# A change to a kernel

A Trainium2 kernel in raw Bass. Each change is traced through the code before it is run; then its result is given, and at the end why.

## The inputs

From the reference program:

~~~python
D_MODEL = 1024
BATCH = 1
SEQ = 256
DEPTH = 2
MEM_LEN = 256
NORM_EPS = 1e-6
SWA_Q_HEADS = 8
SWA_KV_HEADS = 2
SWA_HEAD_DIM = 64
SWA_WINDOW = 128
SWA_BLOCK = 128
ROPE_THETA = 150000.0
MOBA_HEADS = 8
MOBA_HEAD_DIM = 64
MOBA_BLOCK = 256
MOBA_TOPK = 3
MOBA_Q_CHUNK = 64
SSD_D_INNER = D_MODEL
SSD_HEAD_DIM = 64
SSD_HEADS = SSD_D_INNER // SSD_HEAD_DIM
SSD_GROUPS = 2
SSD_D_STATE = 128
SSD_CONV = 4
SSD_CHUNK = 128
DT_MIN = 0.001
DT_MAX = 0.1
X_HEADS = 4
X_HEAD_DIM = D_MODEL // X_HEADS
D_FF = 4 * D_MODEL
N_BRANCH = 3
SWA_Q_W = SWA_Q_HEADS * SWA_HEAD_DIM
SWA_KV_W = SWA_KV_HEADS * SWA_HEAD_DIM
MOBA_W = MOBA_HEADS * MOBA_HEAD_DIM
SSD_BC_W = SSD_GROUPS * SSD_D_STATE
SSD_XBC_W = SSD_D_INNER + 2 * SSD_BC_W
IN_SIZES = (SWA_Q_W, SWA_KV_W, SWA_KV_W, MOBA_W, MOBA_W, MOBA_W, SSD_D_INNER, SSD_XBC_W, SSD_HEADS)
D_IN_PROJ = sum(IN_SIZES)
kernel_name = 'hybrid_swa_moba_ssd_gated_block'
~~~

The reference program's inputs, by name, type and shape:

~~~text
x: float32 [1, 256, 1024]
mem: float32 [1, 256, 1024]
positions: int32 [1, 256]
norm_mix: float32 [2, 1024]
w_in: float32 [2, 1024, 4880]
w_gate: float32 [2, 1024, 3072]
b_gate: float32 [2, 3072]
swa_sinks: float32 [2, 8]
conv_w: float32 [2, 4, 1536]
conv_b: float32 [2, 1536]
dt_bias: float32 [2, 16]
a_log: float32 [2, 16]
d_skip: float32 [2, 16]
ssd_norm: float32 [2, 1024]
w_br_swa: float32 [2, 512, 1024]
w_br_moba: float32 [2, 512, 1024]
w_br_ssd: float32 [2, 1024, 1024]
w_mix_out: float32 [2, 1024, 1024]
norm_cross: float32 [2, 1024]
norm_mem: float32 [2, 1024]
w_cq: float32 [2, 1024, 1024]
w_ckv: float32 [2, 1024, 2048]
w_co: float32 [2, 1024, 1024]
norm_mlp: float32 [2, 1024]
w_up: float32 [2, 1024, 4096]
w_down: float32 [2, 4096, 1024]
final_norm: float32 [1024]
~~~

## The kernel

This version passes the check below. Parts that the changes do not touch are left out, as marked.

~~~python
import math
from contextlib import ExitStack
import numpy as np
import concourse.bass as bass
from concourse import mybir
F32 = mybir.dt.float32
F32R = mybir.dt.float32r
I32 = mybir.dt.int32
ALU = mybir.AluOpType
ACT = mybir.ActivationFunctionType
AX = mybir.AxisListType
P = 128
D = 1024
SEQ = 256
DEPTH = 2
KT = D // P
TT = SEQ // P
EPS = 1e-6
HD = 64
# ... lines 20 to 32 left out
PC_SSDN, PC_CONVW, PC_CONVB, PC_BGATE, PC_ROWS = 32, 40, 88, 100, 124
PC_DTB, PC_EXPA, PC_DSKIP, PC_SINK, PC_ALL = 124, 140, 156, 172, 180
RING = 3
def make_units():
    units = []
    def unit(kind, orient, weight, row, k_tiles, col, cols, act, index, part=0, first=True, last=True):
        units.append(dict(kind=kind, orient=orient, weight=weight, row=row, kt=k_tiles, col=col, cols=cols,
                          act=act, index=index, first=first, last=last, opens=len(units) - part))
    def stripe_b(kind, weight, col, cols, act, j, k_tiles=(4, 4)):
        for part, kt in enumerate(k_tiles):
# ... lines 43 to 77 left out
    def up(f):
# ... lines 79 to 90 left out
UNITS = make_units()
NU = len(UNITS)
assert NU % RING == 0
def first_of(kind, index=0):
    return next(u for u, w in enumerate(UNITS) if w["kind"] == kind and w["index"] == index)
U_QA, U_KVA, U_VB = (first_of(k) for k in ("qa", "kva", "vb"))
U_XBC = [first_of("xbc", j) for j in range(6)]
U_Z = [first_of("z", j) for j in range(2)]
U_SWA = U_KVA + 2
U_GATE, U_BRA, U_BRB, U_BRC, U_MIX = (first_of(k) for k in ("gate", "branch_a", "branch_b", "branch_c", "mix"))
U_KX, U_QX, U_VX, U_CO, U_UP = (first_of(k) for k in ("kx", "qx", "vx", "co", "up"))
# ... lines 102 to 109 left out
DT_SLOT = U_VB + 1
# ... lines 111 to 113 left out
NORM_TURN_SLOT = {1: U_MIX, 2: U_QX - 2}
# ... lines 115 to 117 left out
CROSS_SLOT0 = U_QX + 1
# ... lines 119 to 122 left out
CLOSINGS = [(3, 0, 0, 0), (7, 0, 1, 0), (11, 1, 0, 0), (15, 1, 1, 0),
            (17, 2, 0, 0), (19, 2, 0, 1), (21, 2, 1, 0), (23, 2, 1, 1)]
CLOSE_SLOT = [job_slot(c[0]) + 2 for c in CLOSINGS]
TURN_SLOT = [s + (2 if i < 3 else 1) for i, s in enumerate(CLOSE_SLOT)]
# ... lines 127 to 138 stand in the diff
    out = []
    if s == ACS_SLOT:
        out.append((YB_, ("acs",)))
    if s == CB_SLOT:
# ... lines 143 to 145 left out
    if s in XS_SLOTS:
        out += [(YB_, ("xs", XS_SLOTS.index(s), 0)), (SB_, ("xs", XS_SLOTS.index(s), 1))]
# ... lines 148 to 160 left out
    for i, (_, branch, tile, group) in enumerate(CLOSINGS):
# ... lines 162 to 166 left out
    for n in (1, 2):
        if s == NORM_TURN_SLOT[n]:
            out += [(SB_ + b, ("norm", n, b)) for b in range(4)]
# ... lines 170 to 189 left out
        for key in unit_banks(u, w):
# ... lines 191 to 197 left out
        for bank, key in slot_banks(u):
# ... lines 199 to 201 left out
class Signal:
    def __init__(self, sem, per_layer, credit=0):
        self.sem, self.per_layer, self.credit = sem, per_layer, credit
    def at(self, l, n):
        assert n + self.credit > 0
        return self.sem, l * self.per_layer + (n + self.credit)
class Steps:
    def __init__(self, eng, sem):
        self.eng, self.sem, self.n = eng, sem, 0
# ... lines 211 to 218 left out
def trunk(nc, a, out):
    ctx = ExitStack()
    with ctx:
        top = [-(-nc.sbuf_base // 64) * 64]
        def at(name, shape, dtype, offset):
            return nc.alloc_sbuf_tensor_at(name, shape, dtype, offset=offset)
# ... lines 225 to 235 left out
        x_sb = keep("x_sb", [P, TT, D])
        act_both = keep("act_both", [P, 2, KT, SEQ], F32R)
        act_hi, act_lo = act_both[:, 0], act_both[:, 1]
        r_a = region(8192)
        qk_tok = at("qk_tok", [P, TT, 768], F32, r_a)
        z_sb = at("z_sb", [P, TT, D], F32, r_a)
        mem_sb = at("mem_sb", [P, TT, D], F32, r_a)
# ... lines 243 to 246 left out
        xdt = at("xdt", [P, TT, D], F32, r_b)
        v_x = at("v_x", [P, TT, D], F32, r_b)
        r_c = region(16384)
        qkT_b = at("qkT_b", [P, 8, SEQ], F32, r_c)
        v_b = at("v_b", [P, TT, 512], F32, r_c + 8192)
        h_tok = at("h_tok", [P, TT, D], F32, r_c)
# ... lines 253 to 260 stand in the diff
        q_xT = at("q_xT", [P, KT, SEQ], F32, r_d)
        r_e = region(8192)
        yb_hi = at("yb_hi", [P, 4, SEQ], F32R, r_e)
        yb_lo = at("yb_lo", [P, 4, SEQ], F32R, r_e + 4096)
# ... lines 265 to 268 left out
        k_xT = at("k_xT", [P, KT, SEQ], F32, r_f)
        r_g = region(16384)
        g_sb = at("g_sb", [P, KT, SEQ], F32, r_g)
        mg_sb = at("mg_sb", [P, KT, SEQ], F32, r_g + 8192)
        o_hi = at("o_hi", [P, KT, SEQ], F32R, r_g)
        o_lo = at("o_lo", [P, KT, SEQ], F32R, r_g + 8192)
# ... lines 275 to 280 left out
        xdec = keep("xdec", [P, D])
        acsT = at("acsT", [SSD_HEADS, SEQ], F32, top[0] - 4 * D)
# ... lines 283 to 294 left out
        half = keep("half", [P, DEPTH, PC_ROWS])
# ... lines 296 to 308 left out
        mark_sb = keep("mark_sb", [P, 17])
# ... lines 310 to 323 left out
        def sem(name):
            return ctx.enter_context(nc.semaphore(name))
        loads = [2 if w["kind"] == "kva" else 1 for w in UNITS]
        raw_loaded = [Signal(sem(f"raw_loaded{i}"), 16 * sum(loads[i::RING])) for i in range(RING)]
# ... lines 328 to 361 left out
        decay_exp = Signal(sem("decay_exp"), 1)
        xdec_ready = Signal(sem("xdec_ready"), 1)
        ssd_y = Signal(sem("ssd_y"), 4)
        ssd_sq = Signal(sem("ssd_sq"), 4)
# ... lines 366 to 371 stand in the diff
        xmax_ready = Signal(sem("xmax_ready"), 4)
        xprobs = Signal(sem("xprobs"), 4, 1)
        xo_hi = Signal(sem("xo_hi"), 4)
        up_lo = Signal(sem("up_lo"), 16)
# ... lines 376 to 391 left out
        def bank(key):
            return psum[:, BANK_OF[key][0], :]
# ... lines 394 to 399 left out
        def is_read(l, key):
            b, k = BANK_OF[key]
            return bank_free[b], l * BANK_USES[b] + (k + 2)
# ... lines 403 to 415 left out
        def wait_read(eng, l, keys):
            last = {}
            for key in keys:
                b, k = BANK_OF[key]
                if b not in last or k > BANK_OF[last[b]][1]:
                    last[b] = key
            for key in last.values():
                eng.wait_ge(*is_read(l, key))
        def free(key):
            return bank_free[BANK_OF[key][0]]
# ... lines 426 to 428 left out
        for key, (b, k) in sorted(BANK_OF.items(), key=lambda kv: (kv[1][0], kv[1][1])):
# ... lines 430 to 436 left out
        inv = nc.inline_tensor(
            (np.float32(ROPE_THETA) ** (-np.arange(HD // 2, dtype=np.float32) / np.float32(HD // 2)))
            .astype(np.float32)[None, :], "rope_inverse_frequencies")
# ... lines 440 to 445 stand in the diff
            return ap.unsqueeze(2).to_broadcast([P, ap.shape[1], n])
        @block.sync
        def _(sp):
            for l in range(DEPTH):
                for u, w in enumerate(UNITS):
                    if u == U_BRC + 1:
                        sp.wait_ge(*ssd_y.at(l, 4))
                        sp.dma_start(mem_sb[:], a["mem"].rearrange("b (t p) d -> p (b t) d", p=P))\
# ... lines 454 to 474 left out
                    n = w["kt"] * w["cols"]
# ... lines 476 to 479 left out
                    dst = raw[:, u % RING, 0:n].rearrange("p (k n) -> p k n", n=w["cols"])
                    src = weights[w["weight"]][l, w["row"]:w["row"] + w["kt"] * P, :]
                    src = src.rearrange("(k p) n -> p k n", p=P)
# ... lines 483 to 485 left out
                    if l == 0 and u == 0:
                        sp.dma_start(dst[:, 0:2, :], src[:, 0:2, w["col"]:w["col"] + n]).then_inc(raw_first, 16)
# ... lines 488 to 503 left out
        def _(pool):
# ... lines 505 to 533 left out
            def norm(n, t0, t1, mean_made, made):
# ... lines 535 to 538 left out
            def weigh(l, n):
                _, c, q = job_of(n)
                if n == SSD_JOB0:
                    pool.wait_ge(*is_read(l, ("cb",)))
# ... lines 543 to 547 left out
            for l in range(DEPTH):
                for t in range(TT):
                    pool.wait_ge(*sq_done.at(l, t + 1))
                    norm(0, t, t + 1, pool_steps.at(l, t + 1), rstd_done.sem)
                pool.wait_ge(*decay_exp.at(l, 1))
                pool.wait_ge(*acs_stored.at(l, 16))
                pool.wait_ge(*is_read(l, ("xs", 1, 0)))
# ... lines 555 to 565 left out
                for n in (1, 2, 3):
                    pool.wait_ge(*sq_done.at(l, 2 * n + 2))
                    norm(n, 0, TT, pool_steps.at(l, 6 + n), rstd_done.sem)
# ... lines 569 to 577 left out
        def _(act):
            act.dma_start(rows[0:KT, :, :], a["norm_mix"].rearrange("l (k p) -> k l p", p=P)).then_inc(mix_loaded, 16)
# ... lines 580 to 588 left out
            def hi(l, u):
                w, slot = UNITS[u], u % RING
                n = w["kt"] * w["cols"]
                act.wait_ge(*raw_loaded[slot].at(l, 16 * sum(loads[slot:u + 1:RING])))
                act.wait_ge(*unit_done.at(l, prev_user(u) + 1))
                act.activation(w_hi[:, slot, 0:n], raw[:, slot, 0:n], ACT.Copy).then_inc(hi_ready.sem, 1)
# ... lines 595 to 598 left out
            def norm_gain_hi(l, n, banks=range(4)):
                dst = hm_hi if n == 1 else act_hi
                if n == 1:
                    act.wait_ge(*unit_done.at(l, U_MIX))
                if n == 2:
                    act.wait_ge(*unit_done.at(l, U_KX))
                for b in banks:
                    act.wait_ge(*is_full(l, ("norm", n, b)))
# ... lines 607 to 614 left out
                    for kk in range(2):
                        k = 2 * b + kk
                        ins = act.activation(dst[:, k, :], bank(("norm", n, b))[:, kk * SEQ:(kk + 1) * SEQ],
                                             ACT.Copy, scale=cols[:, l, PC_NORM[n] + k:PC_NORM[n] + k + 1])
                    ins.then_inc(norm_hi.sem, 1)
            def out_of_bank(l, key, dst, src=None):
                src = bank(key) if src is None else src
                act.activation(dst, src, ACT.Copy).then_inc(free(key), 1)
            def two(ap):
                return ap.rearrange("p (k n) -> p k n", n=SEQ)
            def evacuate(l, u):
                w, j = UNITS[u], UNITS[u]["index"]
                kind = w["kind"]
                if not w["last"] or kind in ("qa", "kva", "branch_a", "branch_b", "branch_c", "mix",
                                             "co", "down"):
                    return
                if kind == "xbc":
                    act.wait_ge(*conv_done.at(l, j + 1))
                    act.activation(tmp[:, 1, :], tmp[:, 0, :], ACT.Tanh).then_inc(conv_tanh.sem, 1)
                    return
                if kind == "up":
# ... lines 636 to 640 left out
                    for m in range(2):
                        ins = act.activation(tmp[:, j % 2, m * SEQ:(m + 1) * SEQ], bank((u, m))[:, SEQ:2 * SEQ],
                                             ACT.Copy)
                    ins.then_inc(up_lo.sem, 1)
                    act.wait_ge(*relu_sq.at(l, j + 1))
                    act.activation(relu_hi[:, (j // 2) % 2, 2 * (j % 2):2 * (j % 2) + 2, :], two(pT_sb[:, j % 2, :]),
# ... lines 647 to 653 stand in the diff
                elif kind == "qx":
                    out_of_bank(l, (u, 0), q_xT[:, 2 * j:2 * j + 2, :], two(bank((u, 0))))
                elif kind in ("vb", "vx"):
                    for t in range(TT if kind == "vb" else 1):
                        key = unit_bank(u, t)
                        dst = v_b[:, t, :] if kind == "vb" else v_x[:, t, 512 * j:512 * j + 512]
                        out_of_bank(l, key, dst)
                elif kind == "z":
                    act.wait_ge(*xbc_ready.at(l, 4 + j))
                    for t in range(TT):
                        if j == 1:
                            act.wait_ge(*is_read(l, unit_bank(U_Z[0], t)))
                        act.activation(tmp[:, t, :], bank(unit_bank(u, t)), ACT.Tanh, scale=0.5)\
                           .then_inc(z_tanh.sem, 1)
                elif kind == "gate":
                    branch, tile = w["col"] // D, (w["col"] % D) // P
                    if branch == 1:
                        act.wait_ge(*is_read(l, (U_BRA + 1, 1)))
                    if branch == 2:
                        act.wait_ge(*is_read(l, (U_BRB + 1, 1)))
                    for m in range(2):
                        b0 = PC_BGATE + branch * KT + tile + m
                        ins = act.activation(g_sb[:, tile + m, :], bank((u, 0))[:, m * SEQ:(m + 1) * SEQ],
                                             ACT.Tanh, bias=half[:, l, b0:b0 + 1], scale=0.5)
                    ins.then_inc(free((u, 0)), 1)
            def merged_hi(l, j):
                act.wait_ge(*mg_ready.at(l, j + 1))
                act.activation(act_hi[:, 2 * j:2 * j + 2, :], mg_sb[:, 2 * j:2 * j + 2, :], ACT.Copy, scale=0.5)\
# ... lines 682 to 709 left out
            def close_hi_part(l, i):
                _, branch, t, g = CLOSINGS[i]
                src = bank(("closeT", i))
                act.wait_ge(*is_full(l, ("closeT", i)))
                if branch < 2:
                    dst = (ya_hi, yb_hi)[branch]
# ... lines 716 to 720 left out
                for k in range(4):
                    c = PC_SSDN + 4 * g + k
                    ins = act.activation(yc_hi[:, 4 * g + k, t * P:(t + 1) * P], src[:, k * P:(k + 1) * P], ACT.Copy,
                                         scale=cols[:, l, c:c + 1])
                ins.then_inc(close_hi.sem, 1)
            def cross_exps(l, h):
# ... lines 727 to 730 left out
                for t in range(TT):
                    ins = act.activation(s_sb[:, h % 2, t * SEQ:(t + 1) * SEQ],
                                         bank(("xscore", h))[:, t * SEQ:(t + 1) * SEQ], ACT.Exp,
                                         bias=xmax[:, t:t + 1], scale=rstd[:, 2, t:t + 1],
                                         accum_out=xden[:, t:t + 1])
                ins.then_inc(free(("xscore", h)), 1)
# ... lines 737 to 740 left out
            def start(l):
# ... lines 742 to 748 left out
                act.activation(w_hi[:, 0, 0:1024], raw[:, 0, 0:1024], ACT.Copy).then_inc(hi_first.sem, 1)
                act.wait_ge(*raw_loaded[0].at(l, 16))
                act.activation(w_hi[:, 0, 1024:2048], raw[:, 0, 1024:2048], ACT.Copy).then_inc(hi_ready.sem, 1)
# ... lines 752 to 763 left out
                if l == 0:
                    act.wait_ge(cols_ready, 1)
                    act.activation(half[:], cols[:, :, 0:PC_ROWS], ACT.Copy, scale=0.5).then_inc(half_ready, 1)
# ... lines 767 to 769 left out
            for l in range(DEPTH):
                for u, w in enumerate(UNITS):
# ... lines 772 to 803 left out
                    if u in (U_CO + 2, U_CO + 3):
                        norm_gain_hi(l, 3, ((0, 1), (2, 3))[u - U_CO - 2])
                    evacuate(l, u)
                    if w["kind"] == "branch_c":
# ... lines 808 to 813 stand in the diff
                        act.activation(expa[:], cols[:, l, PC_EXPA:PC_DSKIP], ACT.Exp)\
                           .then_inc(a_exp.sem, 1)
                    exps(l, job_at(u))
                    if 0 <= h < X_HEADS:
# ... lines 818 to 833 left out
            upper = slice(512, D)
            for t in range(TT):
# ... lines 836 to 843 left out
                act.activation(h_tok[:, t, upper], h_tok[:, t, upper], ACT.Copy, scale=rstd[:, 4, t:t + 1])\
# ... lines 845 to 848 left out
        def _(pe):
            pe.wait_ge(ident_ready, 1)
            pe.wait_ge(mix_loaded, 16)
            pe.transpose(psum[:, 2, 0:KT], rows[0:KT, 0, :], ident[0:KT, 0:KT]).then_inc(mix_turned, 1)
            def rows_turn():
                pe.wait_ge(par_loaded, NPAR)
                pe.wait_ge(mix_cols, 1)
                for l in range(DEPTH):
# ... lines 857 to 863 stand in the diff
                w = UNITS[u]
                act, j = w["act"], w["index"]
                if act == "relu":
                    pe.wait_ge(*relu_l.at(l, 2 * (j // 2) + 2))
                elif act == "merged":
                    pe.wait_ge(*mg_lo.at(l, 2 if w["first"] else 4))
                elif u > 0 and UNITS[u - 1]["act"] == act and (u != U_CO + 1):
                    return
                elif act == "mem":
                    wait_read(pe, l, [("norm", 1, b) for b in range(4)])
                elif act in ("h", "hq", "hf"):
                    return
                elif act == "o":
                    wait_read(pe, l, [("xvalues", h) for h in ((0, 1) if w["first"] else (2, 3))])
                else:
                    pe.wait_ge(*is_read(l, ("closeT", {"y_swa": 1, "y_moba": 3, "y_ssd": 7}[act])))
            def unit(l, u, tiles=range(TT)):
                w, slot = UNITS[u], u % RING
                kt, n = w["kt"], w["cols"]
# ... lines 883 to 887 left out
                if u < 2:
                    pe.wait_ge(*is_read(l, ("norm", 0, 2 * tiles[0] + u)))
                turned = {U_QX: 2}.get(u)
                if w["first"]:
                    for t, key in enumerate(unit_banks(u, w)):
                        if w["orient"] == "A" or t in tiles:
                            pe.wait_ge(*is_free(l, key))
                if w["act"] == "relu":
                    a_hi, a_lo = relu_hi[:, (w["index"] // 2) % 2], relu_lo[:, (w["index"] // 2) % 2]
                else:
                    a_hi, a_lo = operands[w["act"]]
                m_hi = w_hi[:, slot, 0:kt * n].rearrange("p (k n) -> p k n", n=n)
                m_lo = w_lo[:, slot, 0:kt * n].rearrange("p (k n) -> p k n", n=n)
                k0 = w["row"] // P if w["act"] != "relu" else 0
                if w["kind"] == "up":
                    whole = range(kt)
                    pieces = ((0, whole[:4]), (1, whole[:4]), (0, whole[4:]), (1, whole[4:])) if u == U_UP else \
                        ((0, whole), (1, whole))
                    for i, (m, ks) in enumerate(pieces):
                        dst = bank(unit_bank(u, m))
                        if u == U_UP and i == 1:
                            norm_turn(l, 3, (2, 3))
                        for k in ks:
                            if u == U_UP and m == 0 and k % 2 == 0:
# ... lines 912 to 917 stand in the diff
                    for m in range(n // P):
                        if m == 1:
                            inner(l, u)
                        dst = bank(unit_banks(u, w)[m // 2])[:, (m % 2) * SEQ:(m % 2 + 1) * SEQ]
                        for k in range(kt):
                            if turned and m == 0 and k % 2 == 0:
                                pe.wait_ge(*is_read(l, ("norm", turned, k // 2)))
                            cs = slice(m * P, (m + 1) * P)
                            pe.matmul(dst, m_hi[:, k, cs], a_hi[:, k, :], start=k == 0, stop=False)
                            pe.matmul(dst, m_hi[:, k, cs], a_lo[:, k, :], start=False, stop=False)
                            ins = pe.matmul(dst, m_lo[:, k, cs], a_hi[:, k, :], start=False, stop=k == kt - 1)
                else:
                    for t in tiles:
                        if t == 1:
                            inner(l, u)
                        dst = bank(unit_bank(u, t))[:, 0:n]
                        for k in range(kt):
# ... lines 935 to 938 left out
                            first, last = w["first"] and k == 0, w["last"] and k == kt - 1
                            ts = slice(t * P, (t + 1) * P)
                            pe.matmul(dst, a_hi[:, k0 + k, ts], m_hi[:, k, :], start=first, stop=False)
                            pe.matmul(dst, a_hi[:, k0 + k, ts], m_lo[:, k, :], start=False, stop=False)
                            ins = pe.matmul(dst, a_lo[:, k0 + k, ts], m_hi[:, k, :], start=False, stop=last)
                if TT - 1 in tiles:
                    ins.then_inc(unit_done.sem, 1)
                elif u in GROUP_ENDS:
# ... lines 947 to 956 left out
            def norm_turn(l, n, banks=range(4)):
                src = mem_sb if n == 1 else x_sb
                for b in banks:
# ... lines 960 to 962 left out
                    if n == 2 and b == 0:
                        wait_read(pe, l, [unit_bank(U_MIX + 1 + 2 * j, t) for j in range(2) for t in range(TT)])
                    if n == 3 and b in (0, 2):
                        wait_read(pe, l, [unit_bank(U_CO + 1 + b, t) for t in range(TT)])
# ... lines 967 to 973 left out
            def inner(l, u):
                if u == ACS_SLOT:
                    pe.wait_ge(const_made, NCONST)
                    pe.wait_ge(*adt_ready.at(l, 1))
                    pe.wait_ge(*is_free(l, ("acs",)))
                    dst = bank(("acs",))
                    pe.matmul(dst[:, 0:2 * SSD_HEADS], tri[:], a_dt[:].rearrange("p t h -> p (t h)"),
                              start=True, stop=True)
                    pe.matmul(dst[:, 2 * SSD_HEADS:3 * SSD_HEADS], ones[:], a_dt[:, 0, :],
                              start=True, stop=True)
                    for t in range(TT):
                        ins = pe.matmul(dst[0:SSD_HEADS, (t + 1) * P:(t + 2) * P], a_dt[:, t, :], tri[:],
                                        start=True, stop=True)
                    ins.then_inc(full(("acs",)), 1)
                if u == CB_SLOT:
                    pe.wait_ge(*xbc_ready.at(l, 6))
                    pe.wait_ge(*is_free(l, ("cb",)))
                    for c in range(TT):
                        for g in range(SSD_GROUPS):
                            i = SSD_GROUPS * c + g
                            ins = pe.matmul(bank(("cb",))[:, i * P:(i + 1) * P], xbcT[:, 8 + g, c * P:(c + 1) * P],
                                            xbcT[:, 10 + g, c * P:(c + 1) * P], start=True, stop=True)
                    ins.then_inc(full(("cb",)), 1)
                if u == BTOK_SLOT:
                    pe.wait_ge(*xbc_ready.at(l, 5))
                    pe.wait_ge(*is_free(l, ("btok",)))
                    for g in range(SSD_GROUPS):
                        ins = pe.transpose(bank(("btok",))[:, g * P:(g + 1) * P], xbcT[:, 8 + g, 0:P], ident[:])
                    ins.then_inc(full(("btok",)), 1)
                if u in XS_SLOTS:
                    g = XS_SLOTS.index(u)
                    pe.wait_ge(*xbc_ready.at(l, 4))
                    for t in range(TT):
                        key = ("xs", g, t)
                        pe.wait_ge(*is_free(l, key))
                        for k in range(4):
                            ins = pe.transpose(bank(key)[:, k * P:(k + 1) * P],
                                               xbcT[:, 4 * g + k, t * P:(t + 1) * P], ident[:])
                        ins.then_inc(full(key), 1)
                for i in range(3):
                    if u == TURN_SLOT[i]:
                        close_turn(l, i)
                for h in (2, 3) if u == U_CO else ():
                    cross_values(l, h)
# ... lines 1018 to 1026 left out
                                               qk_tok[:, t, k * P:(k + 1) * P], ident[:])
                    ins.then_inc(full(key), 1)
            def job_scores(l, n):
                branch, t, j = job_of(n)
# ... lines 1031 to 1037 stand in the diff
                k_tile = 4 + (j // 2 if branch == 0 else j)
                for i in range(2):
                    key = ("score", n, i)
                    half_p = slice(i * HD, (i + 1) * HD)
# ... lines 1042 to 1054 left out
            def job_values(l, n):
                branch, t, j = job_of(n)
                if branch < 2:
                    opens = n - j
                    pe.wait_ge(*is_read(l, ("probsT", n)))
# ... lines 1060 to 1072 left out
                else:
                    for i in range(2):
                        hs = slice(head_of(j, i) * HD, (head_of(j, i) + 1) * HD)
# ... lines 1076 to 1081 left out
            def close_turn(l, i):
                job, branch = CLOSINGS[i][:2]
                key = ("closeT", i)
                if branch < 2:
                    pe.wait_ge(*is_read(l, ("values", job - 3)))
                else:
                    pe.wait_ge(*ssd_yn.at(l, i - 3))
                pe.wait_ge(*is_free(l, key))
                for k in range(4):
                    ins = pe.transpose(bank(key)[:, k * P:(k + 1) * P], y_tok[:, k * P:(k + 1) * P], ident[:])
# ... lines 1092 to 1098 stand in the diff
                        ins = pe.matmul(bank(key)[:, t * SEQ:(t + 1) * SEQ], q_xT[:, 2 * h + kk, t * P:(t + 1) * P],
                                        k_xT[:, 2 * h + kk, :], start=kk == 0, stop=kk == 1)
                ins.then_inc(full(key), 1)
            def cross_turn(l, h):
# ... lines 1103 to 1110 left out
            def cross_values(l, h):
                key = ("xvalues", h)
                for t in range(TT):
                    pe.wait_ge(*is_read(l, unit_bank(U_VX + 1 + 2 * (h // 2), t)))
                pe.wait_ge(*is_read(l, ("xprobsT", h)))
# ... lines 1116 to 1122 left out
            for l in range(DEPTH):
                for u in range(NU):
# ... lines 1125 to 1147 left out
                    for i, (_, branch, c, g) in enumerate(CLOSINGS):
                        if branch == 2 and c == 1 and u == CLOSE_SLOT[i]:
                            key = ("yoff", g)
                            if g == 1:
                                pe.wait_ge(*is_read(l, ("states", 1)))
# ... lines 1153 to 1177 left out
        def _(dve):
# ... lines 1179 to 1183 left out
            dve.tensor_copy(cols[:, 0, 0:KT], psum[:, 2, 0:KT]).then_inc(mix_cols, 1)
# ... lines 1185 to 1217 left out
            def norm_gain_lo(l, n, banks=range(4)):
                dst_hi, dst_lo = (hm_hi, hm_lo) if n == 1 else (act_hi, act_lo)
                for b in banks:
                    key = ("norm", n, b)
                    dve.wait_ge(*norm_hi.at(l, 4 * n + b + 1))
                    if n == 0:
# ... lines 1224 to 1229 left out
                        ins.then_inc(free(key), 1)
# ... lines 1231 to 1237 left out
                    ins.then_inc(free(key), 1)
            def rope(l, key, src, n_heads, t, dst, copies):
                shape = [P, n_heads, HD]
                src = src.rearrange("p (h d) -> p h d", d=HD)
                a0 = tmp[:, 0, 0:n_heads * HD].rearrange("p (h d) -> p h d", d=HD)
                a1 = tmp[:, 1, 0:n_heads * HD].rearrange("p (h d) -> p h d", d=HD)
                hf = HD // 2
# ... lines 1245 to 1255 left out
                dst = dst.rearrange("p (h c d) -> p h c d", c=copies, d=HD)
                steps.mark(dve.tensor_tensor(dst[:, :, 0, :], a0, a1, ALU.add))
                dve.tensor_tensor(dst[:, :, 1, :], a0, a1, ALU.add).then_inc(roped.sem, 1)
# ... lines 1259 to 1278 left out
            def conv(l, u, j):
                key = (u, 0)
                y, x = two(tmp[:, 0, :]), two(bank(key))
                if j >= 4:
                    wait_read(dve, l, [unit_bank(U_Z[j - 4], t) for t in range(TT)])
# ... lines 1284 to 1298 left out
                dve.tensor_copy(mark_sb[:, 0:1], x[:, 0, 0:1]).then_inc(free(key), 1)
# ... lines 1300 to 1305 left out
            def add_to_x(key, t, j):
                xs = x_sb[:, t, 512 * j:512 * j + 512]
                dve.tensor_tensor(xs, xs, bank(key), ALU.add).then_inc(free(key), 1)
            def down_out(l, t, j):
# ... lines 1310 to 1315 left out
                dve.scalar_tensor_tensor(xs, bank(key), rstd[:, 3, t:t + 1], xs, ALU.mult, ALU.add)\
                   .then_inc(free(key), 1)
            def start(l):
# ... lines 1319 to 1326 left out
                for part in range(2):
                    dve.wait_ge(*(hi_first, hi_ready)[part].at(l, 1))
                    cs = slice(1024 * part, 1024 * (part + 1))
# ... lines 1330 to 1338 left out
                if l == 0:
                    dve.wait_ge(rows_turned, DEPTH)
                    steps.mark(dve.tensor_copy(cols[:, 0, KT:PC_ROWS], psum[:, 2, KT:PC_ROWS]))
# ... lines 1342 to 1355 left out
            def out_gain(t, j):
                key, cs = ("down", 2 * j + t), slice(512 * j, 512 * (j + 1))
# ... lines 1358 to 1360 left out
                dve.tensor_tensor(h_tok[:, t, cs], x_sb[:, t, cs], gain[:, cs], ALU.mult).then_inc(gained, 1)
# ... lines 1362 to 1366 left out
            def evacuate(l, u):
                w, j = UNITS[u], UNITS[u]["index"]
                kind = w["kind"]
                if u == U_CO + 2:
# ... lines 1371 to 1376 stand in the diff
                if kind == "vx":
                    key = unit_bank(u, 1)
                    dve.tensor_copy(v_x[:, 1, 512 * j:512 * j + 512], bank(key)).then_inc(free(key), 1)
                    return
                if kind == "qa":
                    lo(l, u + RING)
                    for t in range(TT):
                        key = unit_bank(u, t)
                        rope(l, key, bank(key), HEADS, t, qk_tok[:, t, 0:512], 1)
                        dve.tensor_copy(mark_sb[:, 0:1], bank(key)[:, 0:1]).then_inc(free(key), 1)
                        steps.settle()
                        dve.wait_ge(*is_read(l, key))
                        dve.wait_ge(*roped.at(l, t + 1))
                elif kind == "kva":
                    for t in range(TT):
                        key = unit_bank(u, t)
                        src = bank(key)
                        steps.mark(dve.tensor_copy(v_a[:, t, :], src[:, P:SEQ]))
                        rope(l, key, src[:, 0:P], SWA_KV, t, qk_tok[:, t, 512:768], 2)
                        dve.tensor_tensor(sp[:, 2, t * SSD_HEADS:(t + 1) * SSD_HEADS],
                                          src[:, SEQ:SEQ + SSD_HEADS], cols[:, l, PC_DTB:PC_DTB + SSD_HEADS], ALU.add)\
                           .then_inc(free(key), 1)
                        steps.settle()
                        dve.wait_ge(*roped.at(l, 3 + t))
                    wait_read(dve, l, [unit_bank(u, t) for t in range(TT)])
                    dve.scalar_tensor_tensor(sp[:, 0, :], sp[:, 2, :], -1.0, sp[:, 2, :], ALU.mult, ALU.max)\
                       .then_inc(sp_arg.sem, 1)
                elif kind == "xbc":
                    conv(l, u, j)
                elif kind == "z":
                    for t in range(TT):
                        key = unit_bank(u, t)
                        dve.wait_ge(*z_tanh.at(l, 2 * j + t + 1))
                        dve.scalar_tensor_tensor(z_sb[:, t, 512 * j:512 * j + 512], tmp[:, t, :], 1.0, bank(key),
                                                 ALU.add, ALU.mult).then_inc(free(key), 1)
                elif kind in ("branch_a", "branch_b", "branch_c"):
                    for i, key in enumerate(unit_banks(u, w)):
# ... lines 1414 to 1420 stand in the diff
                            continue
                        part = two(tmp[:, i, :])
                        dve.scalar_tensor_tensor(part, g, 1.0, two(bank(key)), ALU.add, ALU.mult)\
                           .then_inc(free(key), 1)
                        dve.wait_ge(*is_read(l, key))
                        steps.settle()
                        ins = dve.tensor_tensor(mg, mg, part, ALU.add)
                        if kind == "branch_b":
# ... lines 1429 to 1432 left out
                elif kind in ("mix", "co"):
                    for t in range(TT):
                        if u != U_CO + 3 or t == 1:
                            add_to_x(unit_bank(u, t), t, j)
                elif kind == "up":
                    dve.wait_ge(*up_lo.at(l, j + 1))
                    for m in range(2):
                        key, s = (u, m), tmp[:, j % 2, m * SEQ:(m + 1) * SEQ]
                        dve.tensor_tensor(s, s, bank(key)[:, 0:SEQ], ALU.add).then_inc(free(key), 1)
                    for m in range(2):
                        dve.wait_ge(*is_read(l, (u, m)))
# ... lines 1444 to 1446 left out
            def merged_lo(l, j):
                dve.wait_ge(*mg_hi.at(l, j + 1))
                cs = slice(2 * j, 2 * j + 2)
                dve.scalar_tensor_tensor(act_lo[:, cs, :], mg_sb[:, cs, :], 0.5, act_hi[:, cs, :].bitcast(F32),
# ... lines 1451 to 1456 left out
            def job_mask(l, n):
# ... lines 1458 to 1481 left out
                for i in range(2):
                    c, key = i * 2 * P, ("score", n, i)
                    dve.tensor_tensor_reduce(s_sb[:, n % 2, c:c + keys], bank(key)[:, 0:keys], mask, 1.0,
                                             -3.0e38, ALU.add, ALU.max, row_max[:, i:i + 1]).then_inc(free(key), 1)
                for i in range(2):
                    dve.wait_ge(*is_read(l, ("score", n, i)))
# ... lines 1488 to 1498 left out
            def close(l, i):
                job, branch, t, g = CLOSINGS[i]
                before = xd_sb[:, g, t, :] if branch == 2 else None
                if branch == 2 and t == 1:
# ... lines 1503 to 1505 left out
                    dve.tensor_tensor(before.rearrange("p (h d) -> p h d", d=HD),
                                      bank(key).rearrange("p (h d) -> p h d", d=HD),
                                      wide(decay[:, 1, 8 * g:8 * g + 8], HD), ALU.mult).then_inc(free(key), 1)
                    dve.wait_ge(*is_read(l, key))
# ... lines 1510 to 1514 left out
                if branch < 2:
                    key = ("values", job - 3)
                    src = bank(key).rearrange("p (h d) -> p h d", d=HD)
# ... lines 1518 to 1522 left out
                    dve.tensor_tensor(y3, src, wide(rden[:], HD), ALU.mult).then_inc(free(key), 1)
                    return
                key = ("values", job - 1)
                dve.tensor_tensor(y_tok[:], bank(key), before, ALU.add).then_inc(free(key), 1)
                dve.wait_ge(*is_read(l, key))
# ... lines 1528 to 1536 left out
            def close_lo_part(l, i):
# ... lines 1538 to 1541 left out
                if branch < 2:
                    d_hi, d_lo = ((ya_hi, ya_lo), (yb_hi, yb_lo))[branch]
                    dve.tensor_tensor(d_lo[:, :, ts], bank(key).rearrange("p (k n) -> p k n", n=P),
                                      d_hi[:, :, ts].bitcast(F32), ALU.subtract).then_inc(free(key), 1)
# ... lines 1546 to 1551 left out
                ins.then_inc(free(key), 1)
            def cross_out_lo(l, h):
                dve.wait_ge(*xo_hi.at(l, h + 1))
                cs = slice(2 * h, 2 * h + 2)
                dve.tensor_tensor(o_lo[:, cs, :], two(bank(("xvalues", h))), o_hi[:, cs, :].bitcast(F32),
                                  ALU.subtract).then_inc(free(("xvalues", h)), 1)
            def sums_of_adt(l):
# ... lines 1559 to 1563 left out
                dve.tensor_tensor(decay[:, 0, :], bank(key)[:, 2 * n:3 * n], acs[:, 0, :], ALU.subtract)\
                   .then_inc(free(key), 1)
                dve.tensor_copy(decay[:, 1, :], acs[:, 1, :]).then_inc(decay_arg.sem, 1)
            def xs_tokens(l, g):
# ... lines 1568 to 1571 left out
                for t in range(TT):
                    key = ("xs", g, t)
                    src = bank(key).rearrange("p (h d) -> p h d", d=HD)
# ... lines 1575 to 1577 left out
                    dve.tensor_tensor(xd_sb[:, g, t, :].rearrange("p (h d) -> p h d", d=HD), src,
                                      wide(cols[:, l, PC_DSKIP + 8 * g:PC_DSKIP + 8 * g + 8], HD), ALU.mult)\
                       .then_inc(free(key), 1)
            start(0)
            for l in range(DEPTH):
                for u, w in enumerate(UNITS):
# ... lines 1584 to 1603 left out
                    if 0 <= h < X_HEADS:
                        if h:
                            dve.wait_ge(*is_read(l, ("xscore", h - 1)))
# ... lines 1607 to 1623 left out
                    if 0 <= h < X_HEADS:
                        dve.wait_ge(*is_read(l, ("xscore", h)))
# ... lines 1626 to 1642 left out
            dve.tensor_scalar(gain[:], gain[:], float(D) ** 0.5, None, ALU.mult).then_inc(gain_ready, 1)
# ... lines 1644 to 1665 left out
~~~

## The check

Each version is built for the chip and then run in the instruction-level simulator with its race detector on. The run must end, and the outputs must be finite and agree with the reference within bounds. A version can fail by a data race, a semaphore race, a deadlock, NaN or inf, wrong values, a read of memory that it has not written, or a refusal by the build. The simulator fills memory that was never written with NaN and refuses most reads of bytes that still belong to an earlier tile. The race detector takes semaphore waits and drains, with what follows from them, as order. Queue order serves between TensorE's matmuls and transposes, except in the row-tile case below; on another engine it does not order a compute instruction's write after an earlier compute instruction's read, whatever the distance. It also counts as data races, when nothing orders them, two engines on one PSUM bank and 32-partition quadrant, reads included; two matmuls from different row tiles of one tiling mode into one bank and quadrant; and two Pool instructions in which different Q7 cores both read or both write the same 16 partitions, the cores being counted from each operand's start partition. A wait on an engine's compute instruction covers its earlier compute instructions. Most reads of SBUF or PSUM bytes last written under another tensor's name are refused, padding included.

## Change 1, to the kernel above

~~~diff
--- before.py
+++ after.py
@@ -127,12 +127,13 @@
 INNER_SLOTS = (ACS_SLOT, BTOK_SLOT, CB_SLOT) + XS_SLOTS + tuple(TURN_SLOT[:3])
 assert len(set(INNER_SLOTS)) == len(INNER_SLOTS)
 SB_, TB_, OB_, YB_ = 4, 5, 6, 7
+MERGED = ('qkb', 'gate', 'kx', 'qx')
 def unit_banks(u, w):
     if w["kind"] == "down":
         return [("down", 2 * (w["index"] % 2) + t) for t in range(TT)]
     if w["orient"] == "B":
         return [(w["opens"], t) for t in range(TT)]
-    if w["kind"] == "up":
+    if w["kind"] == "up" or w["kind"] in MERGED:
         return [(u, m) for m in range(2)]
     return [(u, i) for i in range(w["cols"] // 256)]
 def slot_banks(s):
@@ -253,8 +254,8 @@
         gain = at("gain", [P, D], F32, r_c + 8192)
         yc_hi = at("yc_hi", [P, KT, SEQ], F32R, r_c)
         yc_lo = at("yc_lo", [P, KT, SEQ], F32R, r_c + 8192)
-        hm_hi = at("hm_hi", [P, KT, SEQ], F32R, r_c)
-        hm_lo = at("hm_lo", [P, KT, SEQ], F32R, r_c + 8192)
+        hm_both = at("hm_both", [P, 2, KT, SEQ], F32R, r_c)
+        hm_hi, hm_lo = hm_both[:, 0], hm_both[:, 1]
         r_d = region(8192)
         ya_hi = at("ya_hi", [P, 4, SEQ], F32R, r_d)
         ya_lo = at("ya_lo", [P, 4, SEQ], F32R, r_d + 4096)
@@ -366,6 +367,9 @@
         ssd_rstd = Signal(sem("ssd_rstd"), 4, 1)
         ssd_yn = Signal(sem("ssd_yn"), 4, 1)
         close_hi = Signal(sem("close_hi"), 8)
+        n_merged = sum(w["kind"] in MERGED for w in UNITS)
+        gate_out = Signal(sem("gate_out"), 12)
+        half_out = Signal(sem("half_out"), n_merged)
         mg_ready = Signal(sem("mg_ready"), 4)
         mg_hi = Signal(sem("mg_hi"), 4)
         mg_lo = Signal(sem("mg_lo"), 4)
@@ -440,6 +444,8 @@
         block = ctx.enter_context(nc.Block())
         def prev_user(u):
             return u - RING
+        def merged_until(u):
+            return sum(w["kind"] in MERGED for w in UNITS[:u + 1])
         def unit_bank(u, i):
             return unit_banks(u, UNITS[u])[i]
         def wide(ap, n):
@@ -647,7 +653,24 @@
                                    ACT.Copy).then_inc(relu_h.sem, 1)
                     return
                 act.wait_ge(*unit_done.at(l, u + 1))
-                if kind == "qkb":
+                if kind in MERGED:
+                    if kind == "gate":
+                        branch, tile = w["col"] // D, (w["col"] % D) // P
+                        if branch == 1:
+                            act.wait_ge(*is_read(l, (U_BRA + 1, 1)))
+                        if branch == 2:
+                            act.wait_ge(*is_read(l, (U_BRB + 1, 1)))
+                    for m in range(2):
+                        src = bank((u, m))[:, SEQ:2 * SEQ]
+                        if kind == "gate":
+                            b0 = PC_BGATE + branch * KT + tile + m
+                            ins = act.activation(g_sb[:, tile + m, :], src, ACT.Identity, bias=half[:, l, b0:b0 + 1],
+                                                 scale=0.5)
+                        else:
+                            dst = {"qkb": qkT_b, "kx": k_xT, "qx": q_xT}[kind]
+                            ins = act.activation(dst[:, 2 * j + m, :], src, ACT.Copy)
+                    ins.then_inc(half_out.sem, 1)
+                elif kind == "qkb":
                     out_of_bank(l, (u, 0), qkT_b[:, 2 * j:2 * j + 2, :], two(bank((u, 0))))
                 elif kind == "kx":
                     out_of_bank(l, (u, 0), k_xT[:, 2 * j:2 * j + 2, :], two(bank((u, 0))))
@@ -808,6 +831,11 @@
                         merged_hi(l, w["index"])
                     if u + RING < NU and w["kind"] != "xbc":
                         hi(l, u + RING)
+                    if w["kind"] == "gate" and "gate" in MERGED:
+                        c = (w["col"] % D) // P
+                        for m in range(2):
+                            act.wait_ge(*is_read(l, (u, m)))
+                        act.activation(g_sb[:, c:c + 2, :], g_sb[:, c:c + 2, :], ACT.Tanh).then_inc(gate_out.sem, 1)
                     if u == U_SWA:
                         act.wait_ge(*sp_arg.at(l, 1))
                         act.activation(sp[:, 1, :], sp[:, 0, :], ACT.Exp, scale=-1.0).then_inc(sp_exp.sem, 1)
@@ -857,7 +885,7 @@
                     pe.transpose(psum[:, 2 + l, 0:PC_ROWS], rows[0:PC_ROWS, l, :], ident[0:PC_ROWS, 0:PC_ROWS])\
                       .then_inc(rows_turned, 1)
             operands = {"h": (act_hi, act_lo), "merged": (act_hi, act_lo), "hq": (act_hi, act_lo),
-                        "hf": (act_hi, act_lo), "mem": (hm_hi[:], hm_lo[:]), "o": (o_hi[:], o_lo[:]),
+                        "hf": (act_hi, act_lo), "mem": (hm_hi, hm_lo), "o": (o_hi[:], o_lo[:]),
                         "y_swa": (ya_hi[:], ya_lo[:]), "y_moba": (yb_hi[:], yb_lo[:]),
                         "y_ssd": (yc_hi[:], yc_lo[:])}
             def operand_ready(l, u):
@@ -912,6 +940,18 @@
                                 pe.wait_ge(*is_read(l, ("norm", 3, k // 2)))
                             cs = slice(m * P, (m + 1) * P)
                             pe.matmul(dst, m_hi[:, k, cs], act_both[:, :, k, :], start=k == 0, stop=False)
+                            ins = pe.matmul(dst[:, 0:SEQ], m_lo[:, k, cs], a_hi[:, k, :], start=False,
+                                            stop=k == kt - 1)
+                elif w["kind"] in MERGED:
+                    both = hm_both if w["act"] == "mem" else act_both
+                    for m in range(2):
+                        if m == 1:
+                            inner(l, u)
+                        dst, cs = bank(unit_bank(u, m)), slice(m * P, (m + 1) * P)
+                        for k in range(kt):
+                            if turned and m == 0 and k % 2 == 0:
+                                pe.wait_ge(*is_read(l, ("norm", turned, k // 2)))
+                            pe.matmul(dst, m_hi[:, k, cs], both[:, :, k, :], start=k == 0, stop=False)
                             ins = pe.matmul(dst[:, 0:SEQ], m_lo[:, k, cs], a_hi[:, k, :], start=False,
                                             stop=k == kt - 1)
                 elif w["orient"] == "A":
@@ -1031,7 +1071,7 @@
                 if n == 0:
                     wait_read(pe, l, [("qkT", i) for i in range(1, 3)])
                 if n == 8:
-                    wait_read(pe, l, [(first_of("qkb", i), 0) for i in range(4)] + [unit_bank(U_VB, t) for t in range(TT)])
+                    wait_read(pe, l, [key for i in range(4) for key in unit_banks(first_of("qkb", i), UNITS[first_of("qkb", i)])] + [unit_bank(U_VB, t) for t in range(TT)])
                 for i in range(2):
                     pe.wait_ge(*is_free(l, ("score", n, i)))
                 qk = (qkT_a, qkT_b)[branch]
@@ -1092,7 +1132,8 @@
                 ins.then_inc(full(key), 1)
             def cross_scores(l, h):
                 key = ("xscore", h)
-                wait_read(pe, l, ([(U_KX + i, 0) for i in range(4)] if h == 0 else []) + [(U_QX + h, 0)])
+                wait_read(pe, l, [key for v in ([U_KX + i for i in range(4)] if h == 0 else []) + [U_QX + h]
+                                   for key in unit_banks(v, UNITS[v])])
                 pe.wait_ge(*is_free(l, key))
                 for t in range(TT):
                     for kk in range(2):
@@ -1371,6 +1412,19 @@
                     dve.wait_ge(*tile0_done.at(l, 2))
                     add_to_x(unit_bank(u, 0), 0, 1)
                     return
+                if kind in MERGED:
+                    n = merged_until(u)
+                    dve.wait_ge(*half_out.at(l, n))
+                    for m in range(2):
+                        src = bank((u, m))[:, 0:SEQ]
+                        if kind == "gate":
+                            dst = g_sb[:, (w["col"] % D) // P + m, :]
+                            ins = dve.scalar_tensor_tensor(dst, src, 0.5, dst, ALU.mult, ALU.add)
+                        else:
+                            dst = {"qkb": qkT_b, "kx": k_xT, "qx": q_xT}[kind][:, 2 * j + m, :]
+                            ins = dve.tensor_tensor(dst, dst, src, ALU.add)
+                        ins.then_inc(free((u, m)), 1)
+                    return
                 if not w["last"] or kind in ("qkb", "vb", "kx", "qx", "gate", "down"):
                     return
                 dve.wait_ge(*unit_done.at(l, u + 1))
@@ -1414,7 +1468,10 @@
                         c = w["col"] // P + 2 * i
                         g, mg = g_sb[:, c:c + 2, :], mg_sb[:, c:c + 2, :]
                         if i == 0:
-                            wait_read(dve, l, [(v, 0) for v in range(u - 8, u) if UNITS[v]["kind"] == "gate"])
+                            if "gate" in MERGED:
+                                dve.wait_ge(*gate_out.at(l, 4 * (1 + ("branch_a", "branch_b", "branch_c").index(kind))))
+                            else:
+                                wait_read(dve, l, [(v, 0) for v in range(u - 8, u) if UNITS[v]["kind"] == "gate"])
                         if kind == "branch_a":
                             dve.scalar_tensor_tensor(mg, g, 1.0, two(bank(key)), ALU.add, ALU.mult)\
                                .then_inc(free(key), 1)
~~~

### Trace

1. Hunks in order.
 - `MERGED` and `unit_banks`: qkb, gate, kx and qx units take two PSUM banks `(u, 0)`, `(u, 1)` instead of one.
 - `hm_both` [P, 2, KT, SEQ] replaces the tensors `hm_hi`, `hm_lo` at `r_c`.
 - New signals `gate_out` (12 per layer) and `half_out` (`n_merged` per layer), and the helper `merged_until`.
 - ACT `evacuate`: reads columns 256 to 511 of both banks into the destination.
 - ACT slot loop: in-place Tanh on `g_sb` after `hi(l, u + RING)`.
 - PE `operands["mem"]`; the new PE unit branch; the waits of job 8 and `cross_scores`.
 - DVE `evacuate`: adds columns 0 to 255 and frees both banks; the branch units wait on `gate_out`.

2. Memory of `hm_both`. The size is 2 × 8 × 256 × 4 = 16384 bytes, and `r_c = region(16384)`. The halves sit at 0 and 8192, where `hm_hi` and `hm_lo` stood. `hm_both[:, 0]` has shape [P, KT, SEQ], the form `act_both[:, 0]` already has, so `dst[:, k, :]` in `norm_gain_hi` still indexes it. Writers and the reader `both[:, :, k, :]` now share one name. The old handles' `[:]` went in `operands`. Closed.

3. Does the PE arithmetic keep the three products? For one m, k = 0..7: `m_hi` times `both[:, :, k, :]` streams 2 × 256 = 512 columns, one full bank: columns 0-255 hold hi·hi, 256-511 hold hi·lo. Then `m_lo` times `a_hi` goes to `dst[:, 0:SEQ]`. The Trainium skill's PSUM page says that the first matmul of a group clears the bits of the whole bank; here that first matmul also writes the whole bank, and nothing else opens a group there. At k = 1 both halves accumulate. Output is 512 fp32, one bank. Closed by `start=k == 0`.

4. Which operand pair does each kind use? kx has act "mem", so `hm_both`; the others use `act_both`, whose halves are the pairs for "h" and "hq". For U_QX the wait `is_read(l, ("norm", turned, k // 2))` stays at m = 0, k = 0, 2, 4, 6; that bank is freed by DVE's low-part write, so both halves are ready. `operand_ready` waits all four norm 1 banks for mem. `ins` reaches `unit_done` because `tiles` defaults to both. `inner(l, u)` is still called once, at m = 1. Closed.

5. PSUM hand-over. ACT waits `unit_done.at(l, u + 1)`, reads `[:, SEQ:2 * SEQ]` of m = 0 and 1, then increments `half_out` once on the last; that covers the earlier read. DVE waits `half_out.at(l, n)` before it reads the low columns of either bank. So ACT and DVE never meet in a bank, even at disjoint columns. DVE frees each key once; before, ACT freed the single key once. The next PE writer waits `is_free` on both keys through `for t, key in enumerate(unit_banks(u, w))`. The bank numbers come from lines left out, but they are built from `unit_banks(u, w)`.

6. Counts. With destinations of eight tiles, qkb, kx and qx have 4 units each and gates 3 × 4 = 12, so 24 per layer. First qkb waits 1; the last qx waits 24; layer 1 starts at 25. Every merged unit passes ACT's branch once, on either layer. `gate_out`: branch_a waits 4, branch_b 8, branch_c 12, equal to its `per_layer`. Only ACT increments both, in order.

7. Do all four gates of a branch precede its first branch unit? If they were interleaved, waiting for 4 would hang. The unit list is left out. The old wait collected gates in `range(u - 8, u)`; for branch_c with two stripes of two parts, the second closing unit is base + 3, so the window starts at base − 5 and just takes in gates base − 4 to base − 1. That fits four gates then the branch, though it is not proof.

8. `g_sb` across three writers. ACT Identity writes 0.5·(hi·lo) + half bias; DVE makes `0.5 * src + dst`; ACT waits `is_read(l, (u, m))` for both m, then Tanh in place. The result is tanh(0.5·(sum + b)), as before. DVE reads in the branch units come after `gate_out`. Branch 1's Identity overwrites tiles after `is_read(l, (U_BRA + 1, 1))`, whose increment sits on the last DVE reader of g, itself after the Tanh. DVE's own read then later write is ordered through ACT and `half_out`. For branch 0, ACT remains the first writer of the `r_g` bytes, under the same `unit_done` wait.

9. Other destinations. `qkT_b`, `k_xT`, `q_xT` get an ACT Copy and a DVE add in place over exactly the same elements. PE job 8 now waits `unit_banks` of all four qkb units; `cross_scores` waits both banks of its qx unit and, at h = 0, eight kx keys. `wait_read` takes the latest key per bank, and a later use cannot be freed before an earlier one. So PE sees the DVE result. Other readers of these tensors, if any, stand in lines left out.

10. Legality. Each DVE instruction has one PSUM input and one SBUF input, fp32 out to SBUF. ACT `Identity` with a [P, 1] bias and an immediate scale is an ordinary activation; Copy carries no bias. Neither engine writes PSUM here.

11. Can the new ACT wait in a gate slot lock? ACT in slot u: evacuate(u), `hi(l, u + RING)`, then the wait for DVE evacuate(u). If DVE converts low weights of u + 3 first, `hi` has already been issued. `hi` needs `unit_done` of u, which PE gives independently of this slot's Tanh. A lock needs DVE, before evacuate(u), to wait on ACT work placed after the Tanh, such as `exps(l, job_at(u))`. DVE's slot order is left out; this remains open.

12. Can PE lock through the added banks? PE's cross scores for h need `(U_QX + h, m)`. With `CROSS_SLOT0 = U_QX + 1`, head h belongs to slot U_QX + 1 + h, one after DVE's evacuation of that unit. DVE's wait on `("xscore", h - 1)` is likewise on an earlier head. The two-bank turnover by DVE is what the `up`, `z`, `branch_a` and `branch_b` units already need, though their slots carry other jobs. No printed cycle.

13. Weighing. The riskiest new access is the in-place Tanh on `g_sb`, closed by `act.wait_ge(*is_read(l, (u, m)))` ahead of it and `gate_out` behind it. What stays open is DVE's left-out slot order (a hang) and left-out waits that name an old key (a race). The printed lines show no fault, and the change treats each consumer consistently. The forecast is a pass.

Verdict before the run: it passes the check (chance of passing: 77 in 100).

### Result

The version passed the check. It also gave the right result on a Trainium2 chip.

## Why change 1 passed

A near version failed with a data race:

~~~text
RaceCondition: Single-core race (core 0)
READ(qkT_b_62) without proper synchronization with prior op WRITE(qkT_b_62) which is DVE instruction #55, but this READ is only synchronized with DVE instructions through #53.
Prior Instruction I-9843 : DVE TensorTensor out=[dt.float32@qkT_b_62_set+256:[[2048, 128], [1, 256]]] in=[dt.float32@qkT_b_62_set+256:[[2048, 128], [1, 256]], dt.float32@psum_set+1536:[[4096, 128], [1, 256]]] op=AluOpType.add  update:S[bank_free3]++1
Current Instruction I-9844 : DVE TensorCopy out=[dt.float32@mark_sb_115_set:[[17, 128], [1, 1]]] in=[dt.float32@qkT_b_62_set+256:[[2048, 128], [1, 1]]]  update:S[half_sum]++1
~~~

From that version to this one:

~~~diff
--- before.py
+++ after.py
@@ -370,5 +370,5 @@
         n_merged = sum(w["kind"] in MERGED for w in UNITS)
         gate_out = Signal(sem("gate_out"), 12)
-        half_out, half_sum = Signal(sem("half_out"), n_merged), Signal(sem("half_sum"), n_merged)
+        half_out = Signal(sem("half_out"), n_merged)
         mg_ready = Signal(sem("mg_ready"), 4)
         mg_hi = Signal(sem("mg_hi"), 4)
@@ -834,5 +834,6 @@
                     if w["kind"] == "gate" and "gate" in MERGED:
                         c = (w["col"] % D) // P
-                        act.wait_ge(*half_sum.at(l, merged_until(u)))
+                        for m in range(2):
+                            act.wait_ge(*is_read(l, (u, m)))
                         act.activation(g_sb[:, c:c + 2, :], g_sb[:, c:c + 2, :], ACT.Tanh).then_inc(gate_out.sem, 1)
                     if u == U_SWA:
@@ -1424,5 +1425,4 @@
                             ins = dve.tensor_tensor(dst, dst, src, ALU.add)
                         ins.then_inc(free((u, m)), 1)
-                    dve.tensor_copy(mark_sb[:, 0:1], dst[:, 0:1]).then_inc(half_sum.sem, 1)
                     return
                 if not w["last"] or kind in ("qkb", "vb", "kx", "qx", "gate", "down"):
~~~

The tightest point is the gate's in-place Tanh. ACT must rewrite `g_sb[:, c:c + 2, :]` only after both DVE combines have finished. Here `act.wait_ge(*is_read(l, (u, m)))` for m = 0 and 1 waits on increments carried by the combining instructions themselves, `ins.then_inc(free((u, m)), 1)`. PE waits on the same keys for `qkT_b`, `k_xT` and `q_xT`.

The near version added a marker, `dve.tensor_copy(mark_sb[:, 0:1], dst[:, 0:1])`, to carry `half_sum`. It reads `dst` straight after the DVE add that wrote it, with no wait between. The message names that pair: I-9843 writes `qkT_b` at +256, the m = 1 tile of the first qkb unit; I-9844 reads +256. It knows DVE only through #53, while the write is #55. This version drops the marker and its semaphore.

The deciding rule comes from the message and a skill page: queue order on VectorE does not make a read after a write safe; the Trainium skill's VectorE page says the same and measured stale reads in other forms. Whether this one-element marker read would be stale on a chip was not run.

The trace in hindsight. Step 8 decided it: "ACT waits `is_read(l, (u, m))` for both m, then Tanh in place"; step 13 named that access as the riskiest.

Step 7 is false in "branch_c with two stripes of two parts". `merged_hi(l, w["index"])` runs at every branch_c unit, covers two tiles each time, and `mg_ready` has 4 per layer: four units with indices 0 to 3, each closing its own columns. The window from base − 5 still holds.

Steps 5, 7, 11 and 12 rested partly on left-out lines: bank numbers, unit order, DVE's slot order and the head of each cross slot. The pass settles the hang and race doubts of steps 11 and 13 for the simulator; the chip run gave the right result.

To carry over. When a result is combined by two engines, check that semaphore waits and drains, with what follows from them, order the consumer behind the last combining instruction, as a wait on its increment or on that of a later compute instruction of the same engine does; a VectorE marker that reads the result just written needs a wait or an explicit drain before it.
